# Splitting the prompt's decay-segment work in the SSD scan between VectorE and ScalarE

A Trainium2 kernel in raw Bass, reviewed for correctness before it was run.

## The reference

~~~python
import math
import jax, jax.numpy as jnp
from jax import lax
import numpy as np
D_MODEL = 2048
BATCH = 1
SEQ = 128
DEPTH = 2
DEC_BATCH = 1
DEC_SEQ = 128
PAST_LEN = 128
GRID_W = 64
N_MIXERS = 2
NA_HEADS = 16
NA_HEAD_DIM = D_MODEL // NA_HEADS
WIN_ROWS_MAX = 8
WIN_COLS = 16
Q_COL_BLOCK = 16
K_COL_BAND = Q_COL_BLOCK + WIN_COLS
CTX_Q_BLOCK = 128
SSM_D_INNER = 2 * D_MODEL
SSM_HEAD_DIM = 64
SSM_HEADS = SSM_D_INNER // SSM_HEAD_DIM
SSM_GROUPS = 8
SSM_STATE = 128
SSM_CONV = 3
SSM_CHUNK = 128
SSM_CONV_DIM = SSM_D_INNER + 2 * SSM_GROUPS * SSM_STATE
SSM_IN_DIM = SSM_D_INNER + SSM_CONV_DIM + 2 * SSM_HEADS
D_FF = 4 * D_MODEL
NORM_EPS = 1e-6
NEG_INF = -1e30
kernel_name = "hybrid_na_ssd_prefix_dit_step"
def rms_norm(x, g):
    xf = x.astype(jnp.float32)
    y = xf * lax.rsqrt(jnp.mean(xf * xf, axis=-1, keepdims=True) + NORM_EPS)
    return (y * g.astype(jnp.float32)).astype(x.dtype)
def ada_mod(cond, w, b):
    m = jax.nn.silu(cond) @ w + b
    return jnp.split(m[:, None, :], 6, axis=-1)
def modulate(h, shift, scale):
    return h * (1 + scale) + shift
def qkv_heads(h, w_qkv):
    b, L, _ = h.shape
    qkv = (h @ w_qkv).reshape(b, L, 3, NA_HEADS, NA_HEAD_DIM)
    return qkv[:, :, 0], qkv[:, :, 1], qkv[:, :, 2]
def ctx_self_attention(q, k, v):
    b, L, h, d = q.shape
    nb = L // CTX_Q_BLOCK
    qb = jnp.moveaxis((q * d ** -0.5).reshape(b, nb, CTX_Q_BLOCK, h, d), 1, 0)
    def block(qi):
        s = jnp.einsum('bqhd,bkhd->bhqk', qi, k).astype(jnp.float32)
        p = jax.nn.softmax(s, axis=-1).astype(v.dtype)
        return jnp.einsum('bhqk,bkhd->bqhd', p, v)
    o = lax.map(block, qb)
    return jnp.moveaxis(o, 0, 1).reshape(b, L, h, d)
def neighborhood_attention(q, k, v, ck, cv, rpb):
    b, S, h, d = q.shape
    rows = S // GRID_W
    kr = min(WIN_ROWS_MAX, rows)
    ncb = GRID_W // Q_COL_BLOCK
    r_idx = jnp.arange(rows)
    row_start = jnp.clip(r_idx - kr // 2, 0, rows - kr)
    band_start = jnp.clip(jnp.arange(ncb) * Q_COL_BLOCK - WIN_COLS // 2, 0, GRID_W - K_COL_BAND)
    band_cols = band_start[:, None] + jnp.arange(K_COL_BAND)
    q_cols = jnp.arange(ncb)[:, None] * Q_COL_BLOCK + jnp.arange(Q_COL_BLOCK)
    win_start = jnp.clip(q_cols - WIN_COLS // 2, 0, GRID_W - WIN_COLS)
    kc = band_cols[:, None, :]
    col_ok = (kc >= win_start[..., None]) & (kc < win_start[..., None] + WIN_COLS)
    dcol_idx = jnp.clip(kc - q_cols[..., None], -(WIN_COLS - 1), WIN_COLS - 1) + WIN_COLS - 1
    col_bias = rpb[:, :, dcol_idx]
    kg = k.reshape(b, rows, GRID_W, h, d)
    vg = v.reshape(b, rows, GRID_W, h, d)
    qg = jnp.moveaxis((q * d ** -0.5).reshape(b, rows, ncb, Q_COL_BLOCK, h, d), 1, 0)
    def one_row(args):
        q_r, r, rs = args
        k_blk = jnp.take(lax.dynamic_slice_in_dim(kg, rs, kr, axis=1), band_cols, axis=2)
        v_blk = jnp.take(lax.dynamic_slice_in_dim(vg, rs, kr, axis=1), band_cols, axis=2)
        s_loc = jnp.einsum('bnqhd,bjnkhd->bnqhjk', q_r, k_blk).astype(jnp.float32)
        drow_idx = rs + jnp.arange(kr) - r + WIN_ROWS_MAX - 1
        bias = jnp.take(col_bias, drow_idx, axis=1).transpose(2, 3, 0, 1, 4)
        s_loc = jnp.where(col_ok[:, :, None, None, :], s_loc + bias.astype(jnp.float32), NEG_INF)
        s_ctx = jnp.einsum('bnqhd,bchd->bnqhc', q_r, ck).astype(jnp.float32)
        nloc = kr * K_COL_BAND
        s = jnp.concatenate([s_loc.reshape(b, ncb, Q_COL_BLOCK, h, nloc), s_ctx], axis=-1)
        p = jax.nn.softmax(s, axis=-1).astype(v.dtype)
        p_loc = p[..., :nloc].reshape(b, ncb, Q_COL_BLOCK, h, kr, K_COL_BAND)
        return (jnp.einsum('bnqhjk,bjnkhd->bnqhd', p_loc, v_blk)
                + jnp.einsum('bnqhc,bchd->bnqhd', p[..., nloc:], cv))
    o = lax.map(one_row, (qg, r_idx, row_start))
    return jnp.moveaxis(o, 0, 1).reshape(b, S, h, d)
def centred_dwconv(u, w, bias):
    K = w.shape[0]
    pad = K // 2
    y = lax.conv_general_dilated(u, w[:, None, :], window_strides=(1,), padding=[(pad, K - 1 - pad)],
                                 dimension_numbers=('NWC', 'WIO', 'NWC'), feature_group_count=u.shape[-1])
    return y + bias
def ssd_scan(x, dt, a, bm, cm, d_skip, h0):
    b, L, H, P = x.shape
    G, N = bm.shape[2], bm.shape[3]
    E = H // G
    Q = SSM_CHUNK
    nc = L // Q
    f32 = jnp.float32
    xc = x.reshape(b, nc, Q, G, E, P).astype(f32)
    dtc = dt.reshape(b, nc, Q, G, E).astype(f32)
    bc = bm.reshape(b, nc, Q, G, N).astype(f32)
    cc = cm.reshape(b, nc, Q, G, N).astype(f32)
    a_cum = jnp.cumsum(dtc * a.astype(f32).reshape(G, E), axis=2)
    seg = a_cum[:, :, :, None] - a_cum[:, :, None, :]
    lower = jnp.tril(jnp.ones((Q, Q), dtype=bool))[None, None, :, :, None, None]
    decay = jnp.exp(jnp.where(lower, seg, NEG_INF))
    cb = jnp.einsum('bclgn,bcsgn->bclsg', cc, bc)
    y_diag = jnp.einsum('bclsge,bcsgep->bclgep', cb[..., None] * decay * dtc[:, :, None], xc)
    decay_end = jnp.exp(a_cum[:, :, -1:] - a_cum)
    chunk_states = jnp.einsum('bcsgn,bcsge,bcsgep->bcgepn', bc, decay_end * dtc, xc)
    chunk_decay = jnp.exp(a_cum[:, :, -1])
    def step(hs, inp):
        s_c, d_c = inp
        return hs * d_c[..., None, None] + s_c, hs
    h_fin, h_prev = lax.scan(step, h0.reshape(b, G, E, P, N).astype(f32),
                             (jnp.moveaxis(chunk_states, 1, 0), jnp.moveaxis(chunk_decay, 1, 0)))
    h_prev = jnp.moveaxis(h_prev, 0, 1)
    y_off = jnp.einsum('bclgn,bcgepn,bclge->bclgep', cc, h_prev, jnp.exp(a_cum))
    y = y_diag + y_off + xc * d_skip.astype(f32).reshape(G, E, 1)
    return y.reshape(b, L, H, P).astype(x.dtype), h_fin.reshape(b, H, P, N).astype(x.dtype)
def ssd_mixer(h, w_in, conv_w, conv_b, dt_bias, a_log, d_skip, norm_g, w_out, h0):
    b, L, _ = h.shape
    proj = h @ w_in
    z = proj[..., :SSM_D_INNER]
    xbc = jax.nn.silu(centred_dwconv(proj[..., SSM_D_INNER:SSM_D_INNER + SSM_CONV_DIM], conv_w, conv_b))
    dt_raw = proj[..., SSM_D_INNER + SSM_CONV_DIM:].reshape(b, L, 2, SSM_HEADS)
    gn = SSM_GROUPS * SSM_STATE
    xs = xbc[..., :SSM_D_INNER].reshape(b, L, SSM_HEADS, SSM_HEAD_DIM)
    bm = xbc[..., SSM_D_INNER:SSM_D_INNER + gn].reshape(b, L, SSM_GROUPS, SSM_STATE)
    cm = xbc[..., SSM_D_INNER + gn:].reshape(b, L, SSM_GROUPS, SSM_STATE)
    dt = jax.nn.softplus(dt_raw.astype(jnp.float32) + dt_bias.astype(jnp.float32))
    a = -jnp.exp(a_log.astype(jnp.float32))
    y_f, h_f = ssd_scan(xs, dt[:, :, 0], a[0], bm, cm, d_skip[0], h0[:, 0])
    fl = lambda t: jnp.flip(t, axis=1)
    y_b, h_b = ssd_scan(fl(xs), fl(dt[:, :, 1]), a[1], fl(bm), fl(cm), d_skip[1], h0[:, 1])
    y = (y_f + fl(y_b)).reshape(b, L, SSM_D_INNER)
    y = rms_norm(y * jax.nn.silu(z), norm_g)
    return y @ w_out, jnp.stack([h_f, h_b], axis=1)
def setup_inputs(seed: int = 0) -> dict:
    key = jax.random.key(seed)
    ks = iter(jax.random.split(key, 40))
    f32 = jnp.float32
    n_attn = (DEPTH + 1) // 2
    n_ssm = DEPTH // 2
    nrm = lambda shape, s: jax.random.normal(next(ks), shape, f32) * s
    gain = lambda shape: 1.0 + nrm(shape, 0.02)
    dt0 = jnp.exp(jax.random.uniform(next(ks), (n_ssm, 2, SSM_HEADS), f32, math.log(1e-3), math.log(1e-1)))
    return {
        "x_prompt": nrm((BATCH, SEQ, D_MODEL), 1.0),
        "x_sample": nrm((DEC_BATCH, DEC_SEQ, D_MODEL), 1.0),
        "cache_attn_k": nrm((DEC_BATCH, n_attn, PAST_LEN, NA_HEADS, NA_HEAD_DIM), 1.0),
        "cache_attn_v": nrm((DEC_BATCH, n_attn, PAST_LEN, NA_HEADS, NA_HEAD_DIM), 1.0),
        "state_ssm": nrm((DEC_BATCH, n_ssm, 2, SSM_HEADS, SSM_HEAD_DIM, SSM_STATE), 0.3),
        "c": nrm((DEC_BATCH, D_MODEL), 1.0),
        "c_ctx": nrm((D_MODEL,), 1.0),
        "mod_w": nrm((DEPTH, D_MODEL, 6 * D_MODEL), 0.5 * D_MODEL ** -0.5),
        "mod_b": nrm((DEPTH, 6 * D_MODEL), 0.02),
        "norm_mix": gain((DEPTH, D_MODEL)),
        "norm_mlp": gain((DEPTH, D_MODEL)),
        "mlp_w1": nrm((DEPTH, D_MODEL, D_FF), D_MODEL ** -0.5),
        "mlp_w2": nrm((DEPTH, D_FF, D_MODEL), D_FF ** -0.5),
        "na_wqkv": nrm((n_attn, D_MODEL, 3 * D_MODEL), D_MODEL ** -0.5),
        "na_wo": nrm((n_attn, D_MODEL, D_MODEL), D_MODEL ** -0.5),
        "na_rpb": nrm((n_attn, NA_HEADS, 2 * WIN_ROWS_MAX - 1, 2 * WIN_COLS - 1), 0.1),
        "ssm_w_in": nrm((n_ssm, D_MODEL, SSM_IN_DIM), D_MODEL ** -0.5),
        "ssm_conv_w": nrm((n_ssm, SSM_CONV, SSM_CONV_DIM), SSM_CONV ** -0.5),
        "ssm_conv_b": nrm((n_ssm, SSM_CONV_DIM), 0.02),
        "ssm_dt_bias": dt0 + jnp.log(-jnp.expm1(-dt0)),
        "ssm_a_log": jnp.log(jax.random.uniform(next(ks), (n_ssm, 2, SSM_HEADS), f32, 1.0, 16.0)),
        "ssm_d": 1.0 + nrm((n_ssm, 2, SSM_HEADS), 0.1),
        "ssm_norm": gain((n_ssm, SSM_D_INNER)),
        "ssm_w_out": nrm((n_ssm, SSM_D_INNER, D_MODEL), SSM_D_INNER ** -0.5),
        "final_norm": gain((D_MODEL,)),
    }
def reference(x_prompt, x_sample, cache_attn_k, cache_attn_v, state_ssm, c, c_ctx, mod_w, mod_b,
              norm_mix, norm_mlp, mlp_w1, mlp_w2, na_wqkv, na_wo, na_rpb, ssm_w_in, ssm_conv_w,
              ssm_conv_b, ssm_dt_bias, ssm_a_log, ssm_d, ssm_norm, ssm_w_out, final_norm):
    xp, xs = x_prompt, x_sample
    bp, lp, _ = xp.shape
    bs, ls, _ = xs.shape
    new_k, new_v, new_ssm = [], [], []
    for i in range(DEPTH):
        j = i // N_MIXERS
        mp = ada_mod(c_ctx[None, :], mod_w[i], mod_b[i])
        ms = ada_mod(c, mod_w[i], mod_b[i])
        hp = modulate(rms_norm(xp, norm_mix[i]), mp[0], mp[1])
        hs = modulate(rms_norm(xs, norm_mix[i]), ms[0], ms[1])
        if i % N_MIXERS == 0:
            qp, kp, vp = qkv_heads(hp, na_wqkv[j])
            op = ctx_self_attention(qp, kp, vp).reshape(bp, lp, D_MODEL) @ na_wo[j]
            qs, ks_, vs = qkv_heads(hs, na_wqkv[j])
            os_ = neighborhood_attention(qs, ks_, vs, cache_attn_k[:, j], cache_attn_v[:, j],
                                         na_rpb[j]).reshape(bs, ls, D_MODEL) @ na_wo[j]
            new_k.append(kp)
            new_v.append(vp)
        else:
            h0 = jnp.zeros((bp, 2, SSM_HEADS, SSM_HEAD_DIM, SSM_STATE), xp.dtype)
            op, st = ssd_mixer(hp, ssm_w_in[j], ssm_conv_w[j], ssm_conv_b[j], ssm_dt_bias[j], ssm_a_log[j],
                               ssm_d[j], ssm_norm[j], ssm_w_out[j], h0)
            os_, _ = ssd_mixer(hs, ssm_w_in[j], ssm_conv_w[j], ssm_conv_b[j], ssm_dt_bias[j], ssm_a_log[j],
                               ssm_d[j], ssm_norm[j], ssm_w_out[j], state_ssm[:, j])
            new_ssm.append(st)
        xp = xp + mp[2] * op
        xs = xs + ms[2] * os_
        hp = modulate(rms_norm(xp, norm_mlp[i]), mp[3], mp[4])
        hs = modulate(rms_norm(xs, norm_mlp[i]), ms[3], ms[4])
        xp = xp + mp[5] * (jnp.square(jax.nn.relu(hp @ mlp_w1[i])) @ mlp_w2[i])
        xs = xs + ms[5] * (jnp.square(jax.nn.relu(hs @ mlp_w1[i])) @ mlp_w2[i])
    y_prompt = rms_norm(xp, final_norm)
    y_sample = rms_norm(xs, final_norm)
    new_attn_k = jnp.stack(new_k, axis=1)
    new_attn_v = jnp.stack(new_v, axis=1)
    new_ssm_state = jnp.stack(new_ssm, axis=1)
    return (y_prompt, y_sample, new_attn_k, new_attn_v, new_ssm_state)
_drawn_inputs = setup_inputs
def setup_inputs(seed=0):
    import zlib
    import numpy as np
    out = dict(_drawn_inputs(seed))
    spreads = {}
    factors = {'norm_mlp': 4.452, 'na_rpb': 8.0, 'ssm_d': 4.258, 'ssm_norm': 8.0, 'final_norm': 2.85}
    for name, (base, spread) in spreads.items():
        noise = np.random.default_rng([zlib.crc32(name.encode()), seed]).standard_normal(out[name].shape)
        drawn = base * np.exp(spread * noise) if base else spread * noise
        out[name] = __import__('jax').numpy.asarray(drawn.astype(out[name].dtype))
    for name, factor in factors.items():
        out[name] = (out[name] * factor).astype(out[name].dtype)
    return out
~~~

## The kernel before

This version passed the check below.

Parts that the change does not touch are left out, as marked.

~~~python
from contextlib import ExitStack
import numpy as np
import concourse.bass as bass
from concourse import mybir
F32 = mybir.dt.float32
F32R = mybir.dt.float32r
ALU = mybir.AluOpType
ACT = mybir.ActivationFunctionType
AX = mybir.AxisListType
P = 128
D = 2048
KT = D // P
SEQ = 128
TOK = 2 * SEQ
HEADS = 16
GRID_W = 64
WIN_ROWS_MAX = 8
WIN_COLS = 16
DFF = 4 * D
D_INNER = 2 * D
SSM_HEADS = 64
SSM_GROUPS = 8
XT_TILES = D_INNER // P
XBC_TILES = XT_TILES + 2 * SSM_GROUPS
NORM_EPS = 1e-6
NEG = -1e30
CH_KT = 4
CH_N = 512
HALF = CH_KT // 2 * CH_N
RAW_SLOTS = 4
MOD_BLOCKS = 6 * KT
N_QUARTERS = DFF // D
PAT = {
# ... lines 34 to 78 left out
def program(nc, ins, outs):
# ... lines 80 to 82 left out
    N_CHUNKS = ph[-1].T0 + ph[-1].m * ph[-1].n
# ... lines 84 to 91 left out
    with ctx:
        base = (nc.sbuf_base + 31) // 32 * 32
        arena = ctx.enter_context(nc.sbuf_tensor("arena", [P, (nc.sbuf_usable_end - base - 64) // 4], F32))
# ... lines 95 to 104 left out
        def sem(name):
            return ctx.enter_context(nc.semaphore(name))
# ... lines 107 to 110 left out
        X = sb("X", [P, KT, TOK])
        at_HL = place[0]
        HL = sb("HL", [P, KT, 2 * TOK], F32R)
        at_HID = place[0]
        HID = sb("HID", [P, KT, 2 * TOK], F32R)
        at_R = place[0]
        ROOM = sb("ROOM", [P, XBC_TILES, TOK])
        U = sb("U", [P, 4, TOK])
        PAR = sb("PAR", [P, 5, P])
# ... lines 120 to 128 left out
        dt_tok = sb("dt_tok", [P, 2, P])
        ac_tok = sb("ac_tok", [P, 2, P])
        w_end = sb("w_end", [P, P])
        d_sum = sb("d_sum", [P, XT_TILES])
# ... lines 133 to 136 left out
        SQ = sb("SQ", [P, KT, TOK], offset=at_R + 16384)
        rows = sb("rows", [P, 5, P], offset=at_R + 32768)
        d_all = sb("d_all", [P, 2, SSM_HEADS], offset=at_R + 36864)
        win = sb("win", [P, 2, P], offset=at_R + 38912)
        csil = sb("csil", [P, 2, KT], offset=at_R + 40960)
        biasm = sb("biasm", [P, HEADS, P], offset=at_HID + 24576)
        qT = sb("qT", [P, KT, TOK], offset=at_R)
        kT = sb("kT", [P, KT, TOK], offset=at_R + 16384)
        vT = sb("vT", [P, KT, TOK], offset=at_R + 32768)
        ck = sb("ck", [P, D], offset=at_HL)
        cv = sb("cv", [P, D], offset=at_HL + 8192)
        v_tok = sb("v_tok", [P, 2, D], offset=at_HL + 16384)
        k_tok = sb("k_tok", [P, D], offset=at_R + 32768)
        prob = sb("prob", [P, 2, 384], offset=at_R + 40960)
        probT = sb("probT", [P, 2, 384], offset=at_R + 40960 + 3072)
        ckT = sb("ckT", [P, 2, P], offset=at_R + 40960 + 6144)
        smax = sb("smax", [P, 2, 2], offset=at_R + 40960 + 7168)
        ssum = sb("ssum", [P, 2, 2], offset=at_R + 40960 + 7200)
        zS = sb("zS", [P, XT_TILES, TOK], offset=at_HID)
        bc = [sb("bc_prompt", [P, 2, 8, P], offset=at_HL),
              sb("bc_sample", [P, 2, 8, P], offset=at_w_hi + 4 * CH_KT * CH_N)]
        cbm = sb("cbm", [P, 2, 2, P], offset=at_HL + 8192)
        xd = sb("xd", [P, 3, 2, 512], offset=at_HL + 10240)
        h0T = sb("h0T", [P, 2, 512], offset=at_HL + 22528)
        ea = sb("ea", [P, 2, 4, P], offset=at_HL + 26624)
        s_out = sb("s_out", [P, 4, P], offset=at_HL + 30720)
        s_in = U
        b_tok = rbc
        y_tok = sb("y_tok", [P, 2, D], offset=at_R)
        bank = [ctx.enter_context(nc.psum_tensor(f"bank{i}", [P, 512], F32)) for i in range(8)]
        STAT, MCOL, MROW = bank[5], bank[6], bank[7]
        ac_dram = nc.dram_tensor("ac_scratch", (P, TOK), F32, kind="Internal").ap()
        raw_in = [sem(f"raw_in{i}") for i in range(RAW_SLOTS)]
        hi_ready = sem("hi_ready")
        lo_ready = sem("lo_ready")
        w_read = sem("w_read")
        evac = sem("evac")
        bank_free = sem("bank_free")
        group_out = sem("group_out")
        e2_step = sem("e2_step")
        silu_out = sem("silu_out")
        m_rows_in = sem("m_rows_in")
        m_cols = sem("m_cols")
        mod_out = sem("mod_out")
        cin = sem("cin")
        rin = sem("rin")
        xin = sem("xin")
        bin_ = sem("bin_")
        gin = sem("gin")
        act_step, dve_step = sem("act_step"), sem("dve_step")
        par_t, par_in = sem("par_t"), sem("par_in")
        cond_in = sem("cond_in")
        x_t, x_in = sem("x_t"), sem("x_in")
        init = sem("init")
        sq_ready, stat_ready, rms_root = sem("sq_ready"), sem("stat_ready"), sem("rms_root")
        scaled, oper_hi, oper = sem("scaled"), sem("oper_hi"), sem("oper")
        kv_in = sem("kv_in")
        vt_t, vt_in = sem("vt_t"), sem("vt_in")
        kvout = sem("kvout")
        ck_t, ck_in = sem("ck_t"), sem("ck_in")
        sc_ready, mx_ready, ex_ready, pr_ready = sem("sc_ready"), sem("mx_ready"), sem("ex_ready"), sem("pr_ready")
        pt_t, pt_in, o_ready = sem("pt_t"), sem("pt_in"), sem("o_ready")
        dt_a, dt_v, dt_t, dt_p, ac_w = sem("dt_a"), sem("dt_v"), sem("dt_t"), sem("dt_p"), sem("ac_w")
        fr_t, cb_ready, xd_ready, h0_in, bt_in = (sem(n) for n in ("fr_t", "cb_ready", "xd_ready", "h0_in", "bt_in"))
        si_in = sem("si_in")
        bc_in = [[sem(f"bc_in{r}{d}") for d in range(2)] for r in range(2)]
        fx_t, ea_used = sem("fx_t"), sem("ea_used")
        ea_in = sem("ea_in")
        seg_v, seg_a, dec_ready, mm_ready = (sem(n) for n in ("seg_v", "seg_a", "dec_ready", "mm_ready"))
        ea_ready, unit_pe, st_pe, st_sb, st_done = (sem(n) for n in ("ea_ready", "unit_pe", "st_pe", "st_sb", "st_done"))
        yo_pe, y_sb = sem("yo_pe"), sem("y_sb")
        yz, ysq, ysq_pe, y_root, y_sc, y_hi, y_op = (sem(n) for n in ("yz", "ysq", "ysq_pe", "y_root", "y_sc", "y_hi", "y_op"))
        f_sc, f_t, f_sb, f_done = (sem(n) for n in ("f_sc", "f_t", "f_sb", "f_done"))
        G_END = {p.name: p.G0 + p.n for p in ph if "L" in p.pat}
        block = ctx.enter_context(nc.Block())
        def runs(eng, p, body, peel=True):
            if p.n <= 2:
                for i in range(p.n):
                    body(i, 0)
                return
            body(0, 0)
            if p.n == 3:
                body(1, 0)
            else:
                with eng.Fori(0, p.n - 2) as s:
                    body(1, s)
            body(p.n - 1, 0)
        def first_splits(p):
            if p.pat == "LM":
                return {0: ((), (2,)), 1: ((), (3, 4)), 2: ((), (5, 6)), 3: ((), (7,))}
            return {0: ((), ()), 1: ((), ()), 2: ((2,), ()), 3: ((3,), ())}
        after_norm = {1, 5, 13, 16, 18}
        @block.sync
        def _(sp):
            for p in ph:
                def body(rep, shift, p=p):
                    free, col0 = [], rep * p.width
                    if not isinstance(shift, int):
                        free = [sp.snap(2 * (p.T0 + rep * p.m + c - RAW_SLOTS + 1) + shift * (2 * p.m))
                                for c in range(p.m)]
                        col0 = sp.snap(rep * p.width + shift * p.width)
                    for c, (typ, q) in enumerate(p.chunks):
                        T = p.T0 + rep * p.m + c
                        if T >= RAW_SLOTS:
                            sp.wait_ge(lo_ready, free[c] if free else 2 * (T - RAW_SLOTS + 1))
                        n = p.width if typ == "L" else CH_N
                        dst = raw[:, T % RAW_SLOTS, 0:CH_KT * n].rearrange("p (t n) -> p t n", t=CH_KT)
                        sp.dma_start(dst, chunk_source(ins, p, col0, typ, q)).then_inc(raw_in[T % RAW_SLOTS], 16)
                runs(sp, p, body)
        @block.gpsimd
        def _(pool):
            c = ins["consts"]
            pool.dma_start(ident[:, :], c[:, 0, :]).then_inc(cin, 16)
            pool.dma_start(comb[:, :], c[0:4, 5, 0:2]).then_inc(cin, 16)
            pool.dma_start(flip[:, :], c[:, 6, :]).then_inc(gin, 16)
            as_rows = lambda a: a.rearrange("(r p) -> r p", p=P)
            row_sets = [
                [(ins["mod_b"][0], 0, 96), (ins["c_ctx"], 96, 16), (ins["c"][0], 112, 16)],
                [(ins["mod_b"][1], 0, 96), (ins["norm_mix"][0], 96, 16), (ins["norm_mix"][1], 112, 16)],
                [(ins["ssm_conv_w"][0, 0], 0, 48), (ins["ssm_conv_w"][0, 1], 48, 48),
                 (ins["norm_mlp"][0], 96, 16), (ins["norm_mlp"][1], 112, 16)],
                [(ins["ssm_conv_w"][0, 2], 0, 48), (ins["ssm_conv_b"][0], 48, 48), (ins["ssm_norm"][0], 96, 32)],
                [(ins["final_norm"], 0, 16)],
            ]
            for s, parts in enumerate(row_sets):
                for a, r0, n in parts:
                    pool.dma_start(rows[r0:r0 + n, s, :], as_rows(a)).then_inc(rin, 16)
            pool.dma_start(x_tok[:, 0, :], ins["x_prompt"][0]).then_inc(xin, 16)
            pool.dma_start(x_tok[:, 1, :], ins["x_sample"][0]).then_inc(xin, 16)
            pool.dma_start(tri[:, :, :], c[:, 1:3, :]).then_inc(gin, 16)
            pool.dma_start(win[:, :, :], c[:, 3:5, :]).then_inc(gin, 16)
            pool.dma_start(d_all[:, :, :], ins["ssm_d"][0:1].to_broadcast([P, 2, SSM_HEADS])).then_inc(gin, 16)
            pool.dma_start(col[:, 0:1], ins["ssm_dt_bias"][0].rearrange("d (h o) -> (d h) o", o=1)).then_inc(gin, 16)
            pool.dma_start(col[:, 1:2], ins["ssm_a_log"][0].rearrange("d (h o) -> (d h) o", o=1)).then_inc(gin, 16)
            rpb = ins["na_rpb"]
            NC, NR = 2 * WIN_COLS - 1, 2 * WIN_ROWS_MAX - 1
# ... lines 273 to 299 left out
            def load_units(g, r):
                for d in range(2):
                    if g:
                        pool.wait_ge(unit_pe, 4 * (g - 1) + 2 * r + d + 1)
                    pool.dma_start(bc[r][:, d, :, :], ac_v[d:d + 1, 8 * g:8 * g + 8, r * SEQ:(r + 1) * SEQ]
                                   .to_broadcast([P, 8, SEQ])).then_inc(bc_in[r][d], 16)
            def load_ea(g):
                if g:
# ... lines 308 to 317 left out
            load_units(0, 1)
            for g in range(SSM_GROUPS):
                more = g + 1 < SSM_GROUPS
                load_ea(g)
                if more:
# ... lines 323 to 327 left out
                if more:
                    load_units(g + 1, 1)
            pool.wait_ge(st_done, 16 * 2 * SSM_GROUPS)
            for r, name in enumerate(("y_prompt", "y_sample")):
                pool.wait_ge(f_sb, 8)
# ... lines 333 to 335 left out
        def _(act):
# ... lines 337 to 397 left out
            def norm_root():
                norms[0] += 1
                act.wait_ge(stat_ready, norms[0])
                act.wait_ge(init, 1)
                nc.scalar.activation(rbc[:, :], STAT[:, 0:TOK], ACT.Sqrt, scale=1.0 / D,
                                     bias=col[:, 3:4]).then_inc(rms_root, 1)
            def norm(g_done, p):
                if g_done is not None:
# ... lines 406 to 426 left out
            phase(1)
            phase(2)
            phase(3)
            def copy_out(n, dst, src, semaphore):
                nc.scalar.activation(dst, src, ACT.Copy).then_inc(semaphore, 1)
            for j in range(8):
                act.wait_ge(vt_t, j + 1)
                nc.scalar.activation(v_tok[:, :, 2 * j * P:(2 * j + 2) * P].rearrange("p g (t d) -> p t g d", t=2),
                                     bank[j % 4][:, :].rearrange("p (t g d) -> p t g d", t=2, g=2),
                                     ACT.Copy).then_inc(vt_in, 1)
            for j in range(4):
                act.wait_ge(vt_t, 8 + j + 1)
                nc.scalar.activation(k_tok[:, 4 * j * P:(4 * j + 4) * P], bank[j % 4][:, :], ACT.Copy).then_inc(vt_in, 1)
            def a_ckT(h):
                act.wait_ge(ck_t, h + 1)
                nc.scalar.activation(ckT[:, h % 2, :], bank[h % 2][:, 384:512], ACT.Copy).then_inc(ck_in, 1)
            def a_exp(h):
                act.wait_ge(mx_ready, h + 1)
                if h >= 2:
                    act.wait_ge(pt_t, h - 1)
                nc.scalar.activation(prob[:, h % 2, 0:128], bank[h % 2][:, 0:128], ACT.Exp,
                                     bias=smax[:, h % 2, 0:1], accum_out=ssum[:, h % 2, 0:1])
                nc.scalar.activation(prob[:, h % 2, 128:384], bank[h % 2][:, 128:384], ACT.Exp,
                                     bias=smax[:, h % 2, 1:2], accum_out=ssum[:, h % 2, 1:2]).then_inc(ex_ready, 1)
            def a_probT(h):
                act.wait_ge(pt_t, h + 1)
                nc.scalar.activation(probT[:, h % 2, :], bank[2 + h % 2][:, 0:384], ACT.Copy).then_inc(pt_in, 1)
            a_ckT(0)
            for s in range(HEADS + 1):
                if s < HEADS:
                    a_exp(s)
                if 1 <= s:
                    a_probT(s - 1)
                if s + 1 < HEADS:
                    a_ckT(s + 1)
            phase(4, norm_next=True)
            act.wait_ge(kvout, 32)
            norm(G_END["wo"], ph[5])
            for k in range(5, 13):
                phase(k, norm_next=k == 12)
            norm(G_END["down0_3"], ph[13])
            phase(13)
            R = lambda j: ROOM[:, j, :]
            act.wait_ge(group_out, G_END["dt"])
            link(nc.scalar.activation(R(1), R(0), ACT.Abs))
            nc.scalar.activation(R(2), R(1), ACT.Exp, scale=-1.0).then_inc(dt_a, 1)
            nc.scalar.activation(col[:, 2:3], col[:, 1:2], ACT.Exp).then_inc(dt_a, 1)
            act.wait_ge(dt_v, 1)
            nc.scalar.activation(R(4), R(3), ACT.Ln).then_inc(dt_a, 1)
            phase(14)
            act.wait_ge(dt_t, 1)
            nc.scalar.activation(dt_tok[:, :, :], bank[4][:, 0:256].rearrange("p (r c) -> p r c", r=2), ACT.Copy)
            nc.scalar.activation(ROOM[:, 9, :], bank[4][:, 256:512], ACT.Copy).then_inc(dt_p, 1)
            act.wait_ge(dt_t, 2)
            nc.scalar.activation(ROOM[:, 10, :], bank[5][:, 0:256], ACT.Copy).then_inc(dt_p, 1)
            act.wait_ge(dt_t, 3)
            nc.scalar.activation(ac_tok[:, :, :], bank[4][:, 0:256].rearrange("p (r c) -> p r c", r=2),
                                 ACT.Copy).then_inc(dt_p, 1)
            act.wait_ge(dt_v, 4)
            nc.scalar.activation(ROOM[:, 12, 0:128], ROOM[:, 11, 0:128], ACT.Exp).then_inc(dt_a, 1)
            phase(15)
            def state_copy(g, d):
                act.wait_ge(st_pe, 2 * g + d + 1)
                if 2 * g + d:
                    act.wait_ge(st_done, 16 * (2 * g + d))
                nc.scalar.activation(s_out[:, :, :], bank[5][:, :].rearrange("p (b n) -> p b n", b=4),
                                     ACT.Copy).then_inc(st_sb, 1)
            for g in range(SSM_GROUPS):
                act.wait_ge(fr_t, 2 * g + 2)
                for d in range(2):
                    nc.scalar.activation(h0T[:, d, :], bank[6 + d][:, :], ACT.Copy).then_inc(h0_in, 1)
                for d in range(2):
                    act.wait_ge(seg_v, 2 * g + d + 1)
                    nc.scalar.activation(bc[0][:, d, :, :], bc[0][:, d, :, :], ACT.Exp).then_inc(dec_ready, 1)
                state_copy(g, 0)
                for d in range(2):
                    act.wait_ge(bc_in[1][d], 16 * (g + 1))
                    for e in range(8):
                        hd = d * SSM_HEADS + 8 * g + e
                        i = nc.scalar.activation(bc[1][:, d, e, :], bc[1][:, d, e, :], ACT.Relu, scale=-1.0,
                                                 bias=ac_tok[:, 1, hd:hd + 1])
                    i.then_inc(seg_a, 1)
                    act.wait_ge(seg_a, 2 * g + d + 1)
                    nc.scalar.activation(bc[1][:, d, :, :], bc[1][:, d, :, :], ACT.Exp,
                                         scale=-1.0).then_inc(dec_ready, 1)
                act.wait_ge(ea_in, 64 * (g + 1))
                nc.scalar.activation(ea[:, :, :, :], ea[:, :, :, :], ACT.Exp).then_inc(ea_ready, 1)
                state_copy(g, 1)
            for t in range(8):
                act.wait_ge(yz, t + 1)
                if t >= 4:
                    act.wait_ge(ysq_pe, t - 3)
                nc.scalar.activation(ROOM[:, 32 + 4 * (t % 4):36 + 4 * (t % 4), :], ROOM[:, 4 * t:4 * t + 4, :],
                                     ACT.Square).then_inc(ysq, 1)
            split(ph[16].T0 + 1, 4, 0)
            act.wait_ge(ysq_pe, 8)
            act.wait_ge(st_done, 16 * 2 * SSM_GROUPS)
            nc.scalar.activation(rbc[:, :], STAT[:, 0:TOK], ACT.Sqrt, scale=1.0 / D_INNER,
                                 bias=col[:, 3:4]).then_inc(y_root, 1)
            for t in range(8):
                act.wait_ge(y_sc, t + 1)
                dst = (HL, HID)[t // 4]
                nc.scalar.activation(dst[:, 4 * (t % 4):4 * (t % 4) + 4, 0:TOK], ROOM[:, 4 * t:4 * t + 4, :],
                                     ACT.Copy).then_inc(y_hi, 1)
                if t < 4:
                    for c in first_splits(ph[16])[t][0] + first_splits(ph[16])[t][1]:
                        split(ph[16].T0 + c, 4, 0)
            phase(16)
            phase(17, norm_next=True)
            norm(G_END["wout1"], ph[18])
            for k in range(18, 26):
                phase(k, norm_next=k == 25)
            act.wait_ge(group_out, G_END["down1_3"])
            squares(range(3, 4))
            norm_root()
            for j in range(8):
                act.wait_ge(f_t, j + 1)
                nc.scalar.activation(y_tok[:, :, 2 * j * P:(2 * j + 2) * P].rearrange("p g (t d) -> p t g d", t=2),
                                     bank[j % 4][:, :].rearrange("p (t g d) -> p t g d", t=2, g=2),
                                     ACT.Copy).then_inc(f_sb, 1)
        @block.vector
        def _(dve):
            dsteps = [0]
            e2 = [0]
            def link(i):
                dsteps[0] += 1
                i.then_inc(dve_step, 1)
                dve.wait_ge(dve_step, dsteps[0])
            def split(T, rate, shift):
                p = owner[T]
                typ, _q = p.chunks[(T - p.T0) % p.m]
                n = HALF if typ == "M" else CH_KT // 2 * p.width
                for u in range(2):
                    dve.wait_ge(hi_ready, 2 * T + u + 1 + shift * (2 * rate))
                    s = slice(u * n, (u + 1) * n)
                    nc.vector.tensor_tensor(w_lo[:, T % 2, s], raw[:, T % RAW_SLOTS, s], w_hi[:, T % 2, s],
                                            ALU.subtract).then_inc(lo_ready, 1)
            E2_STEPS = {"w1": 2, "xbc": 2}
            def phase(k):
                p = ph[k]
                steps = E2_STEPS.get(p.kind, 0)
                e2_0 = e2[0]
                e2[0] += steps * p.n
                def finish(rep, shift):
                    gi = p.G0 + rep
                    dve.wait_ge(bank_free, 4 * (gi + 2) + 4 * shift)
                    tiles = bass.ds(4 * rep + 4 * shift, 4)
                    Uall = U[:, :, :]
                    def step(i, s):
                        i.then_inc(e2_step, 1)
                        dve.wait_ge(e2_step, e2_0 + steps * rep + s + steps * shift)
                    if p.kind in "qkv":
                        dst = {"q": qT, "k": kT, "v": vT}[p.kind]
                        i = nc.vector.tensor_scalar(dst[:, tiles, :], Uall, float(P) ** -0.5 if p.kind == "q" else 1.0,
                                                    None, ALU.mult)
                    elif p.kind == "z":
# ... lines 583 to 585 left out
                    elif p.kind == "w1":
                        step(nc.vector.scalar_tensor_tensor(Uall, Uall, 0.0, Uall, ALU.max, ALU.mult), 1)
                        step(nc.vector.tensor_copy(HID[:, tiles, 0:TOK], Uall), 2)
                        i = nc.vector.tensor_tensor(HID[:, tiles, TOK:2 * TOK], Uall, HID[:, tiles, 0:TOK],
                                                    ALU.subtract)
                    elif p.kind == "res":
                        layer, gate = p.more["layer"], p.more["gate"]
# ... lines 593 to 617 left out
                def mod_bias(rep, shift):
# ... lines 619 to 621 left out
                    first = 4 * (g0 + rep)
                    bias = PAR[:, layer, bass.ds(first + 4 * shift, 4)].unsqueeze(2).to_broadcast([P, 4, 2])
                    nc.vector.tensor_tensor(modv[:, layer, bass.ds(first + 4 * shift, 4), :],
                                            MCOL[:, 0:8].rearrange("p (b v) -> p b v", b=4), bias,
                                            ALU.add).then_inc(mod_out, 1)
                def body(rep, shift):
# ... lines 628 to 650 left out
            norms = [0]
            def norm(layer, scale, shift_, gain, p=None, last=False):
                k = norms[0]
                norms[0] += 1
                if not last:
                    dve.wait_ge(mod_out, 1 + max(p.M0 + p.n for p in ph if "M" in p.pat and p.T0 < cur[0]))
                    g = gain.unsqueeze(2).to_broadcast([P, KT, 2])
                    link(nc.vector.scalar_tensor_tensor(modA[:, :, :], modv[:, layer, scale:scale + KT, :], 1.0, g,
                                                        ALU.add, ALU.mult))
                    split(p.T0 + 1, p.m, 0)
# ... lines 661 to 663 left out
                def lo(t):
                    dve.wait_ge(oper_hi, 4 * k + t + 1)
                    s = slice(4 * t, 4 * t + 4)
                    nc.vector.tensor_tensor(HL[:, s, TOK:2 * TOK], SQ[:, s, :], HL[:, s, 0:TOK],
                                            ALU.subtract).then_inc(oper, 1)
                for t in range(4):
                    s = slice(4 * t, 4 * t + 4)
# ... lines 671 to 702 left out
            nc.vector.tensor_tensor(cond[:, :, 2:4], csil[:, :, :].rearrange("p v t -> p t v"), cond[:, :, 0:2],
                                    ALU.subtract).then_inc(cond_in, 1)
            split(0, 4, 0)
            for j in range(8):
# ... lines 707 to 713 left out
            dve.wait_ge(bin_, 64)
            keep = win[:, 0:1, :].to_broadcast([P, HEADS, P])
            neg = win[:, 1:2, :].to_broadcast([P, HEADS, P])
            link(nc.vector.tensor_tensor(biasm[:, :, :], biasm[:, :, :], keep, ALU.mult))
            link(nc.vector.tensor_tensor(biasm[:, :, :], biasm[:, :, :], neg, ALU.add))
            phase(0)
            dve.wait_ge(x_in, 8)
            cur[0] = ph[1].T0
            norm(0, KT, 0, PAR[:, 1, 96:112], ph[1])
            phase(1)
            phase(2)
            phase(3)
            def d_max(h):
                dve.wait_ge(sc_ready, h + 1)
                nc.vector.reduce_max(smax[:, h % 2, 0:1], bank[h % 2][:, 0:128], AX.X, negate=True)
                nc.vector.reduce_max(smax[:, h % 2, 1:2], bank[h % 2][:, 128:384], AX.X,
                                     negate=True).then_inc(mx_ready, 1)
            def d_norm(h):
                dve.wait_ge(ex_ready, h + 1)
                link(nc.vector.reciprocal(ssum[:, h % 2, :], ssum[:, h % 2, :]))
                nc.vector.tensor_scalar(prob[:, h % 2, 0:128], prob[:, h % 2, 0:128], ssum[:, h % 2, 0:1], None, ALU.mult)
                nc.vector.tensor_scalar(prob[:, h % 2, 128:384], prob[:, h % 2, 128:384], ssum[:, h % 2, 1:2], None,
                                        ALU.mult).then_inc(pr_ready, 1)
            def d_out(h):
                dve.wait_ge(o_ready, h + 1)
                link(nc.vector.tensor_copy(HID[:, h, 0:TOK], bank[4 + h % 2][:, 0:TOK]))
                nc.vector.tensor_tensor(HID[:, h, TOK:2 * TOK], bank[4 + h % 2][:, 0:TOK], HID[:, h, 0:TOK],
                                        ALU.subtract).then_inc(oper, 1)
            for s in range(HEADS + 2):
                if s < HEADS:
                    d_max(s)
                if s >= 2:
                    d_out(s - 2)
                if s < HEADS:
                    d_norm(s)
            phase(4)
            dve.wait_ge(kvout, 32)
            cur[0] = ph[5].T0
            norm(0, 4 * KT, 3 * KT, PAR[:, 2, 96:112], ph[5])
            for k in range(5, 13):
                phase(k)
            cur[0] = ph[13].T0
            norm(1, KT, 0, PAR[:, 1, 112:128], ph[13])
            phase(13)
            R = lambda j: ROOM[:, j, :]
            dve.wait_ge(dt_a, 1)
            nc.vector.tensor_scalar(R(3), R(2), 1.0, None, ALU.add).then_inc(dt_v, 1)
            dve.wait_ge(dt_v, 1)
            link(nc.vector.tensor_scalar(R(5), R(3), 1.0, None, ALU.subtract))
            link(nc.vector.tensor_tensor(R(5), R(5), R(2), ALU.subtract))
            link(nc.vector.reciprocal(R(6), R(3)))
            link(nc.vector.tensor_tensor(R(5), R(5), R(6), ALU.mult))
            dve.wait_ge(dt_a, 3)
            link(nc.vector.tensor_tensor(R(4), R(4), R(5), ALU.subtract))
            link(nc.vector.scalar_tensor_tensor(R(7), R(0), 0.0, R(4), ALU.max, ALU.add))
            nc.vector.tensor_scalar(R(8), R(7), col[:, 2:3], -1.0, ALU.mult, ALU.mult).then_inc(dt_v, 1)
            phase(14)
            dve.wait_ge(dt_t, 4)
            dve.wait_ge(dt_p, 3)
            dve.wait_ge(group_out, G_END["z"])
            nc.vector.tensor_tensor(ROOM[:, 11, 0:128], bank[5][:, 256:384], ac_tok[:, 0, :], ALU.subtract).then_inc(dt_v, 1)
            dve.sem_inc(dt_v, 1)
            dve.wait_ge(dt_a, 4)
            link(nc.vector.tensor_tensor(w_end[:, :], ROOM[:, 12, 0:128], dt_tok[:, 0, :], ALU.mult))
            dve.wait_ge(ac_w, 16)
            phase(15)
            def segments(g):
                for d in range(2):
                    dve.wait_ge(bc_in[0][d], 16 * (g + 1))
                    for e in range(8):
                        hd = d * SSM_HEADS + 8 * g + e
                        i = nc.vector.tensor_scalar(bc[0][:, d, e, :], bc[0][:, d, e, :], ac_tok[:, 0, hd:hd + 1],
                                                    0.0, ALU.subtract, ALU.min)
                    i.then_inc(seg_v, 1)
            def weighted_x(g, kind):
                r = kind % 2
                for d in range(2):
                    hd = d * SSM_HEADS + 8 * g
                    w = (w_end[:, hd:hd + 8] if kind == 2 else dt_tok[:, r, hd:hd + 8]).unsqueeze(2).to_broadcast([P, 8, 64])
                    i = nc.vector.tensor_tensor(xd[:, kind, d, :].rearrange("p (h c) -> p h c", h=8),
                                                bank[r][:, :].rearrange("p (h c) -> p h c", h=8), w, ALU.mult)
                return i
            def y_base(g, r):
                dve.wait_ge(unit_pe, 4 * g + 2 * r + 2)
                for j in range(4):
                    xt = ROOM[:, 4 * g + j, r * SEQ:(r + 1) * SEQ]
                    i = nc.vector.scalar_tensor_tensor(xt, xt, d_sum[:, 4 * g + j:4 * g + j + 1],
                                                       bank[3 + r][:, j * P:(j + 1) * P], ALU.mult, ALU.add)
                return i
            segments(0)
            for g in range(SSM_GROUPS):
                dve.wait_ge(fx_t, g + 1)
                if g:
                    dve.wait_ge(mm_ready, 4 * g)
                for r in range(2):
                    for d in range(2):
                        i = nc.vector.tensor_tensor(cbm[:, r, d, :], bank[2][:, r * P:(r + 1) * P], tri[:, d, :], ALU.mult)
                i.then_inc(cb_ready, 1)
                if g:
                    dve.wait_ge(st_pe, 2 * g)
                nc.vector.tensor_copy(b_tok[:, 0:128], bank[2][:, 256:384]).then_inc(bt_in, 1)
                if g:
                    dve.wait_ge(unit_pe, 4 * g - 2)
                weighted_x(g, 2)
                weighted_x(g, 0).then_inc(xd_ready, 1)
                if g:
                    dve.wait_ge(unit_pe, 4 * g)
                weighted_x(g, 1).then_inc(xd_ready, 1)
                dve.wait_ge(cb_ready, g + 1)
                for r in range(2):
                    for d in range(2):
                        dve.wait_ge(dec_ready, 4 * g + 2 * r + d + 1)
                        m = cbm[:, r, d:d + 1, :].to_broadcast([P, 8, P])
                        nc.vector.tensor_tensor(bc[r][:, d, :, :], bc[r][:, d, :, :], m, ALU.mult).then_inc(mm_ready, 1)
                y_base(g, 0).then_inc(y_sb, 1)
                dve.wait_ge(ea_ready, g + 1)
                for d in range(2):
                    dve.wait_ge(yo_pe, 2 * g + d + 1)
                    i = nc.vector.tensor_tensor(ea[:, d, :, :], ea[:, d, :, :],
                                                bank[6 + d][:, :].rearrange("p (b l) -> p b l", b=4), ALU.mult)
                i.then_inc(ea_used, 1)
                dve.wait_ge(ea_used, g + 1)
                link(y_base(g, 1))
                xa = ROOM[:, 4 * g:4 * g + 4, SEQ:]
                link(nc.vector.tensor_tensor(xa, xa, ea[:, 0, :, :], ALU.add))
                nc.vector.tensor_tensor(xa, xa, ea[:, 1, :, :], ALU.add).then_inc(y_sb, 1)
                if g + 1 < SSM_GROUPS:
                    segments(g + 1)
            for t in range(8):
                dve.wait_ge(silu_out, 20)
                dve.wait_ge(y_sb, 16)
                s = slice(4 * t, 4 * t + 4)
                nc.vector.tensor_tensor(ROOM[:, s, :], ROOM[:, s, :], zS[:, s, :], ALU.mult).then_inc(yz, 1)
            dve.wait_ge(yz, 8)
            split(ph[16].T0 + 1, 4, 0)
            dve.wait_ge(y_root, 1)
            dve.wait_ge(st_done, 16 * 2 * SSM_GROUPS)
            link(nc.vector.reciprocal(rbc[:, :], rbc[:, :]))
            r4 = rbc[:, :].unsqueeze(1).to_broadcast([P, 4, TOK])
            def y_lo(t):
                dve.wait_ge(y_hi, t + 1)
                dst = (HL, HID)[t // 4]
                s = slice(4 * (t % 4), 4 * (t % 4) + 4)
                nc.vector.tensor_tensor(dst[:, s, TOK:2 * TOK], ROOM[:, 4 * t:4 * t + 4, :], dst[:, s, 0:TOK],
                                        ALU.subtract).then_inc(y_op, 1)
            for t in range(8):
                s = slice(4 * t, 4 * t + 4)
# ... lines 861 to 881 left out
        def _(pe):
            def phase(k, ready):
                p = ph[k]
                A = {"HL": HL, "HID": HID, None: None}[p.operand]
                nb = p.width // P
                def body(s):
                    for c, (typ, q) in enumerate(p.chunks):
                        T = p.T0 + c
# ... lines 890 to 1005 left out
            def p_scores(h):
                pe.wait_ge(ck_in, h + 1)
                S = bank[h % 2]
# ... lines 1009 to 1019 left out
            def p_out(h):
# ... lines 1021 to 1023 left out
                O = bank[4 + h % 2]
# ... lines 1025 to 1070 left out
            def views(g):
                return ROOM[:, XT_TILES + g, :], ROOM[:, XT_TILES + SSM_GROUPS + g, :]
            def front_x(g):
                Bt, Ct = views(g)
# ... lines 1075 to 1090 left out
            def unit(g, r, d):
                pe.wait_ge(mm_ready, 4 * g + 2 * r + d + 1)
                if g and d == 0:
                    pe.wait_ge(y_sb, 2 * g - 1 + r)
                for e in range(8):
                    o = 64 * (e % 2)
                    i = nc.tensor.matmul(bank[3 + r][o:o + 64, (e // 2) * P:(e // 2 + 1) * P],
                                         xd[:, r, d, 64 * e:64 * e + 64], bc[r][:, d, e, :],
                                         start=d == 0 and e < 2, stop=d == 1, skip_group_check=True)
                i.then_inc(unit_pe, 1)
# ... lines 1101 to 1108 left out
            front_h(0)
            for g in range(SSM_GROUPS):
                pe.wait_ge(bt_in, g + 1)
                pe.wait_ge(xd_ready, 2 * g + 1)
                end_state(g, 0)
                unit(g, 0, 0)
                unit(g, 0, 1)
                if g + 1 < SSM_GROUPS:
                    front_x(g + 1)
                end_state(g, 1)
# ... lines 1119 to 1127 left out
                unit(g, 1, 1)
                if g + 1 < SSM_GROUPS:
                    front_h(g + 1)
            for t in range(8):
# ... lines 1132 to 1153 left out
_INS = ["x_prompt", "x_sample", "cache_attn_k", "cache_attn_v", "state_ssm", "c", "c_ctx", "mod_w", "mod_b",
        "norm_mix", "norm_mlp", "mlp_w1", "mlp_w2", "na_wqkv", "na_wo", "na_rpb", "ssm_w_in", "ssm_conv_w",
        "ssm_conv_b", "ssm_dt_bias", "ssm_a_log", "ssm_d", "ssm_norm", "ssm_w_out", "final_norm"]
_OUTS = [("y_prompt", (1, 128, 2048)), ("y_sample", (1, 128, 2048)), ("new_k", (1, 1, 128, 16, 128)),
# ... lines 1158 to 1173 left out
def kernel(**inputs):
# ... lines 1175 to 1181 left out
    ins = {name[3:]: nc.dram_tensor(name, a.shape, _mybir.dt.from_np(a.dtype), kind="ExternalInput").ap()
           for name, a in arrays.items()}
    outs = {name: nc.dram_tensor(f"out_{name}", shape, _mybir.dt.float32, kind="ExternalOutput").ap()
# ... lines 1185 to 1189 left out
~~~

## The change

In the SSD scan, VectorE prepared the clamped decay exponents of the prompt for both directions, while ScalarE did so for the sample. This version leaves the prompt's forward direction on VectorE. It moves the backward direction to ScalarE as `Relu(ac - bc)` followed by `Exp` with `scale=-1.0`, the form the sample already uses. A new semaphore `seg_p` orders ScalarE's two passes, `seg_v` now counts one step per group, and ScalarE prepares group g+1 at the end of group g to shorten VectorE's critical path.

~~~diff
--- before.py
+++ after.py
@@ -201,9 +201,9 @@
         si_in = sem("si_in")
         bc_in = [[sem(f"bc_in{r}{d}") for d in range(2)] for r in range(2)]
         fx_t, ea_used = sem("fx_t"), sem("ea_used")
         ea_in = sem("ea_in")
-        seg_v, seg_a, dec_ready, mm_ready = (sem(n) for n in ("seg_v", "seg_a", "dec_ready", "mm_ready"))
+        seg_v, seg_p, seg_a, dec_ready, mm_ready = (sem(n) for n in ("seg_v", "seg_p", "seg_a", "dec_ready", "mm_ready"))
         ea_ready, unit_pe, st_pe, st_sb, st_done = (sem(n) for n in ("ea_ready", "unit_pe", "st_pe", "st_sb", "st_done"))
         yo_pe, y_sb = sem("yo_pe"), sem("y_sb")
         yz, ysq, ysq_pe, y_root, y_sc, y_hi, y_op = (sem(n) for n in ("yz", "ysq", "ysq_pe", "y_root", "y_sc", "y_hi", "y_op"))
         f_sc, f_t, f_sb, f_done = (sem(n) for n in ("f_sc", "f_t", "f_sb", "f_done"))
@@ -490,15 +490,24 @@
                 if 2 * g + d:
                     act.wait_ge(st_done, 16 * (2 * g + d))
                 nc.scalar.activation(s_out[:, :, :], bank[5][:, :].rearrange("p (b n) -> p b n", b=4),
                                      ACT.Copy).then_inc(st_sb, 1)
+            def segments(g):
+                act.wait_ge(bc_in[0][1], 16 * (g + 1))
+                for e in range(8):
+                    hd = SSM_HEADS + 8 * g + e
+                    i = nc.scalar.activation(bc[0][:, 1, e, :], bc[0][:, 1, e, :], ACT.Relu, scale=-1.0,
+                                             bias=ac_tok[:, 0, hd:hd + 1])
+                i.then_inc(seg_p, 1)
+            segments(0)
             for g in range(SSM_GROUPS):
                 act.wait_ge(fr_t, 2 * g + 2)
                 for d in range(2):
                     nc.scalar.activation(h0T[:, d, :], bank[6 + d][:, :], ACT.Copy).then_inc(h0_in, 1)
-                for d in range(2):
-                    act.wait_ge(seg_v, 2 * g + d + 1)
-                    nc.scalar.activation(bc[0][:, d, :, :], bc[0][:, d, :, :], ACT.Exp).then_inc(dec_ready, 1)
+                act.wait_ge(seg_v, g + 1)
+                nc.scalar.activation(bc[0][:, 0, :, :], bc[0][:, 0, :, :], ACT.Exp).then_inc(dec_ready, 1)
+                act.wait_ge(seg_p, g + 1)
+                nc.scalar.activation(bc[0][:, 1, :, :], bc[0][:, 1, :, :], ACT.Exp, scale=-1.0).then_inc(dec_ready, 1)
                 state_copy(g, 0)
                 for d in range(2):
                     act.wait_ge(bc_in[1][d], 16 * (g + 1))
                     for e in range(8):
@@ -511,8 +520,10 @@
                                          scale=-1.0).then_inc(dec_ready, 1)
                 act.wait_ge(ea_in, 64 * (g + 1))
                 nc.scalar.activation(ea[:, :, :, :], ea[:, :, :, :], ACT.Exp).then_inc(ea_ready, 1)
                 state_copy(g, 1)
+                if g + 1 < SSM_GROUPS:
+                    segments(g + 1)
             for t in range(8):
                 act.wait_ge(yz, t + 1)
                 if t >= 4:
                     act.wait_ge(ysq_pe, t - 3)
@@ -777,15 +788,14 @@
             link(nc.vector.tensor_tensor(w_end[:, :], ROOM[:, 12, 0:128], dt_tok[:, 0, :], ALU.mult))
             dve.wait_ge(ac_w, 16)
             phase(15)
             def segments(g):
-                for d in range(2):
-                    dve.wait_ge(bc_in[0][d], 16 * (g + 1))
-                    for e in range(8):
-                        hd = d * SSM_HEADS + 8 * g + e
-                        i = nc.vector.tensor_scalar(bc[0][:, d, e, :], bc[0][:, d, e, :], ac_tok[:, 0, hd:hd + 1],
-                                                    0.0, ALU.subtract, ALU.min)
-                    i.then_inc(seg_v, 1)
+                dve.wait_ge(bc_in[0][0], 16 * (g + 1))
+                for e in range(8):
+                    hd = 8 * g + e
+                    i = nc.vector.tensor_scalar(bc[0][:, 0, e, :], bc[0][:, 0, e, :], ac_tok[:, 0, hd:hd + 1],
+                                                0.0, ALU.subtract, ALU.min)
+                i.then_inc(seg_v, 1)
             def weighted_x(g, kind):
                 r = kind % 2
                 for d in range(2):
                     hd = d * SSM_HEADS + 8 * g
~~~

## The check

The check is the build for the chip, then a run in the instruction-level simulator with its race detector on. The run must end, and the outputs must be finite and agree with the reference within bounds. The ways it can end:

A. it passes
B. a data race: two accesses to the same memory (SBUF, PSUM or DRAM) that nothing orders, a PSUM bank conflict among them
C. a semaphore race: a wait that different increments can meet, or an increment or clear that is not ordered with a wait and can change what the wait sees
D. deadlock or hang: instructions wait on each other for ever, whether the build finds the cycle, the simulator stops, or the run times out
E. NaN or inf turns up in an output or on the way
F. wrong values: finite, but they differ from the reference by more than the check allows
G. a read of memory that was never written or still holds another tile's data, or an access out of bounds
H. the build refuses the kernel: no space, an operand or instruction that the hardware rules do not allow, or a check of the builder such as low-precision accumulation
I. the chip stops the program with an error

## The review, before the run

**Arithmetic.** The old VectorE form is `min(bc - ac, 0)` followed by `Exp`. The new form is `Relu(-bc + ac)`, which equals `-min(bc - ac, 0)`, and `Exp` with `scale=-1.0` restores the sign. Bias `ac_tok[:, 0, hd:hd + 1]` with `hd = SSM_HEADS + 8 * g + e` is row r=0, d=1, the column the old loop used. VectorE keeps `hd = 8 * g + e` for d=0. All exponents stay at or below 0, so nothing overflows.

**ScalarE reading its own `ac_tok`.** The Trainium skill's VectorE page says a same-engine read after write needs a semaphore and reports the same staleness for a ScalarE scale operand. `segments(0)` follows `phase(15)`, which follows `act.wait_ge(dt_v, 4)`. VectorE raises `dt_v` by 1 at R(3), R(8) and ROOM 11, plus one `sem_inc`. So 4 requires the ROOM 11 instruction, issued after `dve.wait_ge(dt_p, 3)`. The third `dt_p` increment belongs to the `ac_tok` copy, so the read is ordered.

**Relu to Exp on ScalarE.** Only the eighth Relu carries `seg_p`, and ScalarE completes in order. `act.wait_ge(seg_p, g + 1)` precedes the Exp. The sample path does the same with `seg_a` and passed.

**Counts.**
- `seg_v` now rises once per group, 8 in all, and is waited on as `g + 1`.
- `seg_p` rises 8 times and is waited on as `g + 1`.
- `dec_ready` still rises four times per group, all from ScalarE, in the order (0,0), (0,1), (1,0), (1,1). That matches VectorE's `4 * g + 2 * r + d + 1`.
- `bc_in[0][1]` rises 16 per load, and its waiter is now ScalarE at `16 * (g + 1)`. VectorE no longer touches that half until `dec_ready` reaches 4g+2.

**Reuse of `bc[0][:, 1]`.** The load for g+1 waits for `unit_pe` at 4g+2, the end of `unit(g, 0, 1)`. That unit waits for `mm_ready` 4g+2, hence VectorE's multiply, hence `dec_ready` 4g+2, hence ScalarE's Exp and its earlier `bc_in` wait. Loads cannot overtake that wait, so no two increments compete for it. ScalarE's Relu for g+1 is ordered after the DMA by `bc_in`.

**Lost orderings.** VectorE still waits on `bc_in[0][0]` and `fx_t` before writing `cbm` and `xd` in the HL room. ScalarE's wait for `seg_v` g+1 still implies that VectorE has finished group g-1. The early Relu pass touches only `bc[0][:, 1]` and `ac_tok`.

**Deadlock, the place deserving least trust.** ScalarE now blocks on the prompt load at the end of group g, before `fr_t` of g+1.
- For g=0 in that position, it waits for `bc_in[0][1]` = 32, which needs `unit_pe` = 2. PE's `unit(0, 0, 1)` needs `mm_ready` 2 and so `dec_ready` 2, which ScalarE issued earlier in the same trip.
- `state_copy(0, 1)` also precedes the block, so a pool wait on `st_sb` 2 is met.
- `ea_ready` 1 precedes it too, so VectorE can finish group 0.
- Nothing shown makes the pool's load of g+1 depend on ScalarE work of g+1.
- Before the loop, `segments(0)` needs only the load VectorE also awaited first. ScalarE has finished `phase(15)` by then.

The remaining risk is in lines left out: a further wait on `seg_v` with the old count, or a pool wait on `h0_in` of the next group. Neither has an evident purpose, and the change edits both visible uses of `seg_v`.

**Build.** One more semaphore leaves the total at 88, under the 256 on the core that the skill's overview gives, of which some are reserved. Shapes, dtypes and operand forms match the sample path. No PSUM bank gains a reader or writer.

Chances: A 90%, B 3%, C 1%, D 3%, E 0.5%, F 1.5%, G 0.5%, H 0.3%, I 0.2%.

Forecast: A

## The result

The version passed the check.

## Which parts matter

Each of these was run through the same check:

- the change without its part at lines 498 to 500 (from `for d in range(2):`) of the kernel before: deadlocked ("DeadlockException: Deadlock detected! / simulate(): machine quiescent with 59 timeline(s) still parked — deadlock: /   core 0 I-10837: parked on SemWait { wait: SyncWait { sync_type: semaphore, id: 168, ant_name: Some("dec_ready"), wait_mode: sem_ge_imm, wait_value: Some(2), wait_reg: None }, receive_overhead_ns: 7 }")
- the change without its part at lines 781 to 787 (from `for d in range(2):`) of the kernel before: failed with a data race ("RaceCondition: Single-core race (core 0) / READ(bc_prompt_93) without proper synchronization with prior op WRITE(bc_prompt_93) which is DVE instruction #1907, but this READ is only synchronized with DVE instructions through #1898. / Prior Instruction I-10822 : DVE TensorScalarPtr wait:S[bc_in01]>=16 out=[dt.float32@bc_prompt_93_set+1024:[[2048, 128], [1, 128]]] in=[dt.float32@bc_prompt_93_set+1024:[[2048, 128], [1, 128]], dt.float32@ac_tok_67_set+64:[[256, 128], [1, 1]], 0] op0=AluOpType.subtract reverse0=False op1=AluOpType.min reverse1=False apply_tran")

## Why

Three things have to agree: which engine prepares `bc[0][:, 1]`, which counter ScalarE waits on before `Exp`, and the sign that `Exp` applies. The two runs with a part left out test the first two.

**The counters.** VectorE's new `segments` raises `seg_v` once per group, and ScalarE waits with `act.wait_ge(seg_v, g + 1)`. Leaving out the ScalarE part restores `act.wait_ge(seg_v, 2 * g + d + 1)`, and that run deadlocked.
- In trip g=0 the first old wait asks for 1, which `segments(0)` supplies.
- The second asks for 2, and stands before ScalarE's second `dec_ready` increment.
- VectorE's next `seg_v` increment comes from `segments(1)`, at the end of its trip 0. Before it in that trip stands `dve.wait_ge(dec_ready, 4 * g + 2 * r + d + 1)`, which is 2 for r=0, d=1.
- So VectorE waits for `dec_ready` and ScalarE for `seg_v`. The quoted parked wait is `dec_ready` with value 2.

**One owner for the half.** Leaving out the VectorE part keeps VectorE's d=1 pass beside ScalarE's new Relu pass over the same bytes. That run failed with a data race on `bc_prompt_93`.
- The named write is at `bc_prompt_93_set+1024`. Each direction is 8 × 128 = 1024 elements, so this is d=1, e=0. Its scalar at `ac_tok_67_set+64` is `hd` = 64, and its wait `S[bc_in01]>=16` is g=0.
- The reader is not printed. Had it passed a `seg_v` wait of 1, it would have been ordered after VectorE's eight d=0 instructions. If the numbering runs through them without a gap, they are #1899 to #1906. It was ordered only through #1898, which fits ScalarE's `segments(0)` before the loop. That is an inference.

With both parts in place, only ScalarE prepares the half, so its Relu is ordered on these bytes by the DMA completion in `bc_in[0][1]`.

**Relu, then Exp.** `i.then_inc(seg_p, 1)` sits on the eighth Relu, and `act.wait_ge(seg_p, g + 1)` stands before the `Exp`. The sample path used the same form with `seg_a` in the version that passed before. Dropping the wait was not run.

**Reuse of the buffer.** The load for g+1 waits for `unit_pe` 4g+2, raised by `unit(g, 0, 1)`. That unit needs `mm_ready` 4g+2, which VectorE's multiply raises after `dec_ready` 4g+2. The new DMA therefore cannot overwrite the half while ScalarE, VectorE or TensorE still uses it for group g.

**Place of the early pass.** `segments(g + 1)` blocks ScalarE on 16(g+2). It stands after both prompt `Exp` increments, `ea_ready` and `state_copy(g, 1)`, so the chain above can finish. Moved ahead of the d=1 `Exp`, ScalarE would wait for a load that needs that very `Exp`: a deadlock by reading, not run.

**The bias operand.** `act.wait_ge(dt_v, 4)` needs all four `dt_v` increments. One is on the ROOM 11 subtraction, issued after `dve.wait_ge(dt_p, 3)`, and the third `dt_p` increment is on the `ac_tok` copy. `ac_tok` is therefore written before `segments(0)` reads it.

**Numbers.** `max(ac - bc, 0)` is `-min(bc - ac, 0)`, so `scale=-1.0` on `Exp` gives the old exponent. Without that scale the decay would be a growth, and without `SSM_HEADS` in `hd` the forward column would be used. Neither was run on its own; the run that deadlocked also lacked the scale, but it stopped before any output could be compared.

**Not settled.** Pool's exact load order lies in lines left out; the passing run covers it. No run shows whether VectorE's path became shorter.

## On a chip

A simulator pass does not show that a chip gives the same decay values or that the move saves time. The Trainium skill's "ScalarE: Activation LUTs" page says that `Exp` is a table fit with a measured error of up to 165 ULP on [1,2), and that relu is in every table set, so the added Relu passes by themselves need no table switch. No chip run or timing is shown.

## The review in hindsight

The forecast was right. The deciding steps were the count check ("`seg_v` now rises once per group, 8 in all, and is waited on as `g + 1`") and the ownership check ("VectorE no longer touches that half until `dec_ready` reaches 4g+2").

The two runs with a part left out failed at these two places. The old wait count deadlocked at `dec_ready` 2, and a second writer on the d=1 half raced.

The place it trusted least, ScalarE blocking on the prompt load at the end of group g, was closed by walking `bc_in[0][1]` = 32 back through `unit_pe` 2 and `mm_ready` 2 to `dec_ready` 2, issued earlier in the same trip. The passing run agrees. The residual risk it named, a further `seg_v` wait or a pool dependence in lines left out, did not appear. There is no real flaw to name.

## What to carry to other kernels

When part of a loop's work moves to another engine, change the producer's increments and every waiter's formula together: here the old `2 * g + d + 1` against one increment per group deadlocked. Remove the old engine's pass over the moved bytes as well, since with both passes kept the half raced, even though each pass waits for the DMA. When the new owner starts the next trip's work early, trace its blocking wait back through the other engines' waits and confirm that nothing on that chain needs work which the same engine issues after the wait.
